# A change to a kernel

A Trainium2 kernel in raw Bass. Each change is traced through the code before it is run; then its result is given, and at the end why.

## The inputs

From the reference program:

~~~python
D_MODEL = 1024
BATCH = 1
SEQ = 256
DEPTH = 2
N_MIXERS = 2
N_POOL_LAYERS = (DEPTH + 1) // 2
N_MOBA_LAYERS = DEPTH // 2
POOL_WINDOWS = (2, 4, 8, 16)
N_POOL_GROUPS = len(POOL_WINDOWS)
POOL_GROUP = D_MODEL // N_POOL_GROUPS
HEAD_DIM = 64
N_HEADS = D_MODEL // HEAD_DIM
MOBA_BLOCK = 256
MOBA_TOPK = 3
Q_CHUNK = 128
NUM_BUCKETS = 32
MAX_DISTANCE = 1024
D_FF = 4 * D_MODEL
EPS = 1e-6
DEPTH_2 = 1
N_META = 16
GDN_HEADS = D_MODEL // 256
GDN_DK = 128
GDN_DV = 128
FOX_HEADS = D_MODEL // 128
FOX_DH = 64
D_MIX = GDN_HEADS * GDN_DV + FOX_HEADS * FOX_DH
CONV_K = 4
CHUNK = 64
BLOCK_Q = 128
D_FF_2 = -(-8 * D_MODEL // (3 * 256)) * 256
MASK_VALUE = -1e30
GDN_QKV = 2 * GDN_HEADS * GDN_DK + GDN_HEADS * GDN_DV
IN_SIZES = (GDN_HEADS * GDN_DK, GDN_HEADS * GDN_DK, GDN_HEADS * GDN_DV, GDN_HEADS * GDN_DV,
            GDN_HEADS, GDN_HEADS,
            FOX_HEADS * FOX_DH, FOX_HEADS * FOX_DH, FOX_HEADS * FOX_DH, FOX_HEADS)
D_IN = sum(IN_SIZES)
def setup_inputs(seed=0):
    out = dict(first_inputs(seed))
    for name, value in second_inputs(seed + 1).items():
        if name != "x":
            out[name + "_2"] = value
    return out
def setup_inputs(seed=0):
    import zlib
    import numpy as np
    out = dict(_drawn_inputs(seed))
    spreads = {}
    factors = {'norm_mix': 6.763,
     'norm_mlp': 3.533,
     'pool_scale': 3.283,
     'attn_norm_w_2': 3.532,
     'gdn_norm_w_2': 22.208,
     'ffn_norm_w_2': 12.621,
     'final_norm_w_2': 23.117,
     'fgate_b_2': 2.99}
    for name, (base, spread) in spreads.items():
        noise = np.random.default_rng([zlib.crc32(name.encode()), seed]).standard_normal(out[name].shape)
        drawn = base * np.exp(spread * noise) if base else spread * noise
        out[name] = __import__('jax').numpy.asarray(drawn.astype(out[name].dtype))
    for name, factor in factors.items():
        out[name] = (out[name] * factor).astype(out[name].dtype)
    return out
~~~

## The kernel

This version passes the check below. Parts that the changes do not touch are left out, as marked.

~~~python
import math
from contextlib import ExitStack
import numpy as np
import concourse.bass as bass
from concourse import mybir
F32 = mybir.dt.float32
F32R = mybir.dt.float32r
ALU = mybir.AluOpType
ACT = mybir.ActivationFunctionType
AX_X = mybir.AxisListType.X
P = 128
SEQ = 256
NM = SEQ // P
D = 1024
KD = D // P
META = 16
TT = META + SEQ
EPS = 1e-6
NEG = -1e30
R = 4
SLOT = 4096
# ... lines 22 to 25 left out
HEADS, DH = 16, 64
BUCKETS = 32
FH = 8
# ... lines 29 to 32 left out
N_POOL, N_MLP0, N_QKV, N_WO, N_MOD1, N_WO1, N_MLP1 = 4, 11, 41, 47, 48, 56, 57
MOD0_LOADS = [0, 1, 2, 3, 5, 6, 7, 8, 9, 10, 12, 13]
NMU, MUW = 8, 384
# ... lines 36 to 42 left out
def landed(n):
    s = slot_of(n)
    return s, 16 * len([i for i in range(n + 1) if slot_of(i) == s])
def build(nc, a, out):
    ctx = ExitStack()
    with ctx:
        def sb(name, shape, dt=F32):
            return ctx.enter_context(nc.sbuf_tensor(name, shape, dt))
        def sem(name):
            return ctx.enter_context(nc.semaphore(name))
        raw = sb("raw", [P, R, SLOT])
# ... lines 54 to 57 left out
        f_at = nc.sbuf_base
        hf = sb("hf", [P, KD, TT])
        H = sb("H", [P, KD, TT], F32R)
        L = sb("L", [P, KD, TT], F32R)
        gate = [sb(f"gate{i}", [P, D]) for i in range(2)]
        ident = sb("ident", [P, P])
        ones = sb("ones", [P, P])
        prow = sb("prow", [P, 2, P])
        pcol = sb("pcol", [P, 2, P])
# ... lines 67 to 83 left out
        ccol = sb("ccol", [P, 5, KD])
        modc = sb("modc", [P, 2, 48])
        mods = sb("mods", [P, 6, KD])
        stat = sb("stat", [P, 8, 4])
# ... lines 88 to 90 left out
        rsum = sb("rsum", [P, 32])
        rrec = sb("rrec", [P, 32])
# ... lines 93 to 95 left out
        def at(name, off_k, shape, dt=F32):
            n = int(np.prod(shape[1:]))
            w0 = int(off_k * 256)
            v = arena[0:shape[0], w0:w0 + n]
            if dt is not F32:
                v = v.bitcast(dt)
            if len(shape) == 3:
                v = v.rearrange("p (a b) -> p a b", a=shape[1])
            if len(shape) == 4:
                v = v.rearrange("p (a b c) -> p a b c", a=shape[1], b=shape[2])
            return v
        def fixed(base, name, off_k, shape):
            return nc.alloc_sbuf_tensor_at(name, shape, F32, offset=base + int(off_k * 1024))
        tok = at("tok", 0, [P, NM, D])
        act = at("act", 8, [P, 4, SEQ])
        relu = at("relu", 56, [P, 4, SEQ])
        zrow = sb("zrow", [1, P], mybir.dt.bfloat16)
# ... lines 113 to 131 stand in the diff
        yT = at("yT", 21.5, [P, 12, TT])
        fT = at("fT", 34.5, [P, 12, TT])
        zs = at("zs", 47.5, [P, NM, 512])
        masks = gate[0][:, :].rearrange("p (l c) -> p l c", l=8)
        ncT = at("ncT", 58, [FH, TT])
        cm0 = at("cm0", 8, [P, FH, META + P])
        cm1 = at("cm1", 12.75, [P, FH, TT])
        vt = fixed(f_at, "vt", 0, [P, NM, 512])
        vtm = fixed(f_at, "vtm", 4, [META, 512])
        t_f = fixed(f_at, "t_f", 6, [P, 2, 416])
        P_f = fixed(f_at, "P_f", 9.5, [P, 2, 416])
        PTa = at("PTa", 52, [P, 2, 384])
        PTb = at("PTb", 55.5, [META, 2, 256])
        rf = rsum
        k_t = fixed(f_at, "k_t", 4, [P, NM, GH, P])
        v_t = fixed(f_at, "v_t", 8, [P, NM, GH, P])
# ... lines 148 to 158 left out
        Kdm = fixed(w_at, "Kdm", 26, [META, GH, P])
        qsq = fixed(w_at, "qsq", 28, [P, NM, GH, P])
        DL = at("DL", 0, [P, NM, GH, P])
        E_ = at("E_", 4, [P, NM, GH, P])
        junk_o = fixed(f_at, "junk_o", 0, [P, NM * GH, P])
        Kd = at("Kd", 8, [P, NM, GH, P])
        R1 = at("R1", 12, [P, NM, GH, P])
        R2 = at("R2", 16, [P, NM, GH, P])
        QgT = at("QgT", 34.5, [P, NM, GH, P])
        Sst = at("Sst", 52, [P, GH, P])
        vn = at("vn", 54, [P, GH, P])
        um = at("um", 56, [META, GH, P])
        small = [at(f"small{i}", 58 + 0.25 * i, [P, GH, META]) for i in range(8)]
        Xm, dgm, TTm, Alm, Tm, DLm, Em, ATm = small
        ps = ctx.enter_context(nc.psum_tensor("ps", [P, 8, 512], F32))
# ... lines 174 to 181 stand in the diff
            r_done a_done th_done tl_done
            qkv_mm ev_act ev_dve s_mm t_set p_set pt_mm pt_ev o_mm o_ev rec_set out_st
            row_in xm_in sqm_done par2_in wsm_in mask_in made2 xp_done xnm_done mtr_done hfm_done
            sm_mm sm_set pj_mm pj_ev cv_ev vtm_ev on_sq ob_set conv silu_set tk_d tk_a nc_mm nc_set gs_mm gs_set bc_mm cm_raw cm_set
# ... lines 186 to 189 left out
        S = {n: sem(n) for n in NAMES.split()}
# ... lines 191 to 201 left out
        WIN_COLS = [0, 512, 1024, 1536, 2056, 2568, 3080]
        def before(n):
            return 16 * len([i for i in range(N_FFN) if slot_of(i) == n % R])
        def kview(s):
# ... lines 206 to 211 stand in the diff
            return sum(len(groups(i)) for i in range(1, lv)) + g
        block = ctx.enter_context(nc.Block())
        @block.sync
        def _(e):
            e.dma_start(prow[0:8, 1, :], a["c"].rearrange("b (r p) -> (b r) p", p=P)).then_inc(S["c_in"], 16)
            def load(slot, view, src):
                e.dma_start(view, src).then_inc(raw_in[slot], 16)
            def free_split(t):
                e.wait_ge(S["split_l"], 4 * t + 4)
            def load_mod0(u):
                n = MOD0_LOADS[u]
                if n >= R and n != 8:
                    e.wait_ge(S["mod_rd"], MOD0_LOADS.index(n - R) + 1)
                load(n % R, kview(n % R), wmod[0][:, :, 512 * u:512 * u + 512])
            load_mod0(0)
            e.dma_start(prow[0:96, 0, :], a["b_mod"].rearrange("l (r p) -> (l r) p", p=P)).then_inc(S["par_in"], 16)
            e.dma_start(prow[96:112, 0, :], a["norm_mix"].rearrange("l (r p) -> (l r) p", p=P)).then_inc(S["par_in"], 16)
            e.dma_start(prow[112:128, 0, :], a["norm_mlp"].rearrange("l (r p) -> (l r) p", p=P)).then_inc(S["par_in"], 16)
            e.dma_start(prow[8:16, 1, :], a["pool_scale"].rearrange("b (r p) -> (b r) p", p=P)).then_inc(S["par_in"], 16)
            e.dma_start(prow[16:24, 1, :], a["attn_norm_w_2"].rearrange("b (r p) -> (b r) p", p=P)).then_inc(S["par_in"], 16)
            e.dma_start(prow[24:32, 1, :], a["ffn_norm_w_2"].rearrange("b (r p) -> (b r) p", p=P)).then_inc(S["par_in"], 16)
            e.dma_start(prow[32:80, 1, :], a["conv_w_2"][0].rearrange("j (r p) -> (j r) p", p=P)).then_inc(S["par_in"], 16)
            e.dma_start(rb[0:BUCKETS, :], a["rel_bias"]).then_inc(S["rb_in"], 16)
            e.dma_start(oh[:, :], a["onehot"]).then_inc(S["oh_in"], 16)
            load_mod0(1)
            e.dma_start(x[:, :, :], a["x"][0].rearrange("(m p) d -> p m d", p=P)).then_inc(S["x_in"], 16)
            load_mod0(2)
            load_mod0(3)
            e.wait_ge(S["mod_rd"], 1)
# ... lines 241 to 245 left out
            e.wait_ge(S["mod_rd"], 7)
            load(N_MLP0 % R, kview(N_MLP0 % R), wup[0][:, :, 0:512])
            load_mod0(10)
            e.wait_ge(S["mod_rd"], 10)
# ... lines 250 to 255 left out
            with e.Fori(2, 8) as j:
# ... lines 257 to 260 left out
                for r in range(2):
                    e.wait_ge(S[("mod_acc", "mod_accb")[r]], (9, -1)[r] + j)
# ... lines 263 to 265 left out
            e.wait_ge(S["mod_accb"], 7)
            load(1, kview(1), wqkv[:, :, 0:512])
            e.wait_ge(S["mod_acc"], 17)
            load(0, kview(0), wqkv[:, :, 512:1024])
            for i in range(2, 7):
                free_split(T_QKV + (3 if i == 5 else i - 4))
                src = wqkv[:, :, 512 * i:512 * i + 512] if i < 6 else wo[:, :, 0:512]
                load(slot_of(N_QKV + i), kview(slot_of(N_QKV + i)), src)
            for u in range(NMU):
# ... lines 275 to 289 stand in the diff
                    s = (N_MLP1 + 1 + 2 * r) % R
                    load(s, kview(s), wup[1][:, :, bass.ds(512 * (2 * i + 1 + r), 512)])
                    free_split(T_MLP1 - 2 + 4 * i + 2 * r)
# ... lines 293 to 300 left out
            for i in range(9):
                if i == 0:
                    e.wait_ge(S["res_mul"], 12)
                    e.dma_start(gate[0][:, :], a["norm_final"].partition_broadcast(P)).then_inc(S["row_in"], 16)
                    e.wait_ge(S["t_set"], 2 * HEADS)
# ... lines 306 to 335 left out
            for m in range(NM):
                e.wait_ge(S["fin_set"], m + 1)
                e.dma_start(out[0, P * m:P * m + P, :], tok[:, m, :]).then_inc(S["out_st"], 16)
            e.wait_ge(S["out_st"], 16 * NM)
        @block.gpsimd
# ... lines 341 to 347 stand in the diff
            e.iota(inv16[:, :], [[1, 16]], base=1, channel_multiplier=0,
                   allow_small_or_imprecise_dtypes=True).then_inc(S["made"], 1)
            e.memset(zrow[:, :], 0.0).then_inc(S["made"], 1)
            e.memset(epsc[:, :], EPS).then_inc(S["made"], 1)
            e.wait_ge(S["made"], 6)
            e.memset(rb[BUCKETS:BUCKETS + 1, :], NEG).then_inc(S["made"], 1)
            e.wait_ge(S["f_sb"], 1)
            e.dma_start(scratch, ftab[:, :]).then_inc(S["f_out"], 16)
# ... lines 356 to 361 left out
            e.affine_select(out=wtri[:, :], in_=wtri[:, :], compare_op=ALU.is_ge, fill=0.0, base=-(META + P),
                            pattern=[[1, META + P + TT]], channel_multiplier=-1).then_inc(S["made2"], 1)
# ... lines 364 to 368 left out
            def residual():
                i = nres[0]
                nres[0] += 1
                for c in range(2):
                    e.wait_ge(S["res_mul"], 4 * i + c + 1)
                    e.tensor_tensor(x[:, 0, 512 * c:512 * c + 512], x[:, 0, 512 * c:512 * c + 512],
                                    tok[:, 0, 512 * c:512 * c + 512], ALU.add).then_inc(S["res_add"], 1)
            e.wait_ge(S["x_in"], 16)
# ... lines 377 to 385 left out
            e.wait_ge(S["f_out"], 16)
            e.dma_start(TB, bass.AP(tensor=scratch.tensor, offset=0, ap=[[1, P], [NDIST, HEADS], [1, SEQ]])
                        ).then_inc(S["tb_in"], 16)
            def gate_store(i, l, col, ready):
                e.wait_ge(S["mod_col"], ready)
                e.dma_start(gate_rows[i].rearrange("(r p) -> p r", p=P), modc[:, l, col:col + 8],
# ... lines 392 to 397 left out
            gate_store(0, 0, 40, 12)
            squares(3)
            gate_load(0, 1)
# ... lines 401 to 406 stand in the diff
            gate_load(2, 1)
            residual()
            with e.Fori(8, 16) as j:
                squares(j)
            residual()
            e.wait_ge(S["split_used"], 2 * T_WIN)
# ... lines 413 to 419 left out
            def bc(col, n, w):
                return col.unsqueeze(2).broadcast_to([n, GH, w])
            e.wait_ge(S["tk_d"], 8)
            e.wait_ge(S["split_used"], 2 * T_WIN + 2)
# ... lines 424 to 428 left out
            for i in range(2):
# ... lines 430 to 434 left out
                e.affine_select(out=cm1[:, hs, :], in_=cm1[:, hs, :], compare_op=ALU.is_ge, fill=NEG, base=META + P,
                                pattern=[[0, 4], [-1, TT]], channel_multiplier=1).then_inc(S["cm_set"], 1)
# ... lines 437 to 501 left out
        def _(e):
# ... lines 503 to 541 left out
            def to_hf(scale=None, shift=None):
                i = nfm[0]
                nfm[0] += 1
                for k in range(KD):
                    e.wait_ge(S["tr_done"], 4 * i + k // 2 + 1)
                    src = ps[:, 4 + k // 2, (k % 2) * SEQ:(k % 2 + 1) * SEQ]
                    if scale is None:
                        ins = e.activation(hf[:, k, META:TT], src, ACT.Copy)
                    elif shift is None:
                        ins = e.activation(hf[:, k, META:TT], src, ACT.Copy, scale=scale[:, k:k + 1])
                    else:
                        ins = e.activation(hf[:, k, META:TT], src, ACT.Identity,
                                           scale=scale[:, k:k + 1], bias=shift(k))
                    ins.then_inc(S["hf_done"], 1)
# ... lines 556 to 578 left out
            for g in range(4):
                e.wait_ge(S["pool_chain"], 4 + g + 1)
                e.activation(H[:, 2 * g:2 * g + 2, META:TT], hf[:, 2 * g:2 * g + 2, META:TT], ACT.Copy
                             ).then_inc(S["hs_h"], 1)
# ... lines 583 to 608 left out
            to_hf(mods[:, 2], lambda k: modc[:, 1, k:k + 1])
            split(T_QKV, *landed(N_QKV), cols=True, qs=(2, 3))
            for i in range(6):
# ... lines 612 to 615 left out
                if i < 4:
                    e.wait_ge(S["split_used"], 2 * (T_QKV + i) + 1)
                else:
                    e.wait_ge(S["qkv_mm"], i - 3)
                b = 2 * (i % 4)
                if i < 4:
# ... lines 622 to 628 stand in the diff
            for h in range(HEADS):
                for m in range(NM):
                    c0, w = ((256, 128), (0, 256))[m]
                    e.wait_ge(S["t_set"], 2 * h + m + 1)
# ... lines 633 to 643 stand in the diff
            e.wait_ge(S["mods_set"], 4)
            to_hf(mods[:, 3], lambda k: modc[:, 1, 24 + k:25 + k])
            split(T_MLP1, *landed(N_MLP1), cols=True, qs=(2, 3))
            for b in range(2):
# ... lines 648 to 658 left out
            e.activation(tokm, xm, ACT.Square, accum_out=stat[0:META, 0, NM:NM + 1]).then_inc(S["sqm_done"], 1)
            e.wait_ge(S["sqm_done"], 1)
            e.activation(stat[0:META, 1, NM:NM + 1], stat[0:META, 0, NM:NM + 1], ACT.Sqrt, scale=1.0 / D,
                         bias=epsc[0:META, :]).then_inc(S["sqm_done"], 1)
# ... lines 663 to 667 left out
            for i in range(7):
# ... lines 669 to 672 left out
                if i == 3:
# ... lines 674 to 680 left out
                    e.activation(tks[:, 3, :, :], tks[:, 2, :, :], ACT.Ln, bias=ones[:, 0:1]).then_inc(S["tk_a"], 1)
                    for m in range(NM):
                        e.wait_ge(*((S["pj_mm"], 7) if m == 0 else (S["split_used"], 2 * t + 2)))
                        e.activation(zs[:, m, :], ps[:, m, :], ACT.Copy).then_inc(S["pj_ev"], 1)
# ... lines 685 to 688 left out
                for c in range(4):
                    e.wait_ge(*((S["pj_mm"], pj + c // 2 + 1) if c % 2 == 0 else (S["split_used"], 2 * t + c // 2 + 1)))
                    if i == 0 and c == 0:
                        e.wait_ge(S["made2"], 7)
                    if i < 3:
                        blk = 4 * i + c
# ... lines 695 to 725 left out
            for h in range(FH + 1):
                if h < FH:
                    for m in range(NM):
                        c0, w = ((TT, META + P), (0, TT))[m]
# ... lines 730 to 732 left out
                        e.activation(P_f[:, h % 2, c0:c0 + w], t_f[:, h % 2, c0:c0 + w], ACT.Exp, scale=-1.0,
                                     bias=stat[:, 4 + m, h % 2:h % 2 + 1],
                                     accum_out=rf[:, FH * m + h:FH * m + h + 1]).then_inc(S["fp_set"], 1)
# ... lines 736 to 768 left out
            for m in range(NM):
                e.wait_ge(S["go_mm"], m + 1)
                for h in range(GH):
                    e.activation(junk_o[:, 4 * m + h, :], ps[:, m, P * h:P * h + P], ACT.Square,
                                 accum_out=onrm[:, 0, m, h:h + 1]).then_inc(S["on_sq"], 1)
# ... lines 774 to 819 left out
        def _(e):
            e.wait_ge(S["ptr"], 1)
            e.tensor_copy(ccol[:, 4, :], ps[:, 7, 256:264]).then_inc(S["cc_set"], 1)
            e.wait_ge(S["c_e"], 1)
            e.tensor_scalar(ccol[:, 2, :], ccol[:, 1, :], 1.0, None, ALU.add).then_inc(S["c_s"], 1)
            e.wait_ge(S["c_s"], 1)
            e.reciprocal(ccol[:, 3, :], ccol[:, 2, :]).then_inc(S["c_s"], 1)
            e.wait_ge(S["c_s"], 2)
            e.tensor_tensor(ccol[:, 0, :], ccol[:, 3, :], ccol[:, 4, :], ALU.mult).then_inc(S["c_s"], 1)
            e.wait_ge(S["cpad_z"], 1)
            e.wait_ge(S["c_s"], 3)
            e.tensor_copy(cpad[:, :, 0], ccol[:, 0, :]).then_inc(S["cpad_set"], 1)
            nch = [0]
            def mod_sum(u):
                n = MOD0_LOADS[u]
                e.wait_ge(raw_in[n % R], landed(n)[1])
                if u >= 2:
                    e.wait_ge(S["mod_mm"], u - 1)
                w, dst = kview(n % R), acc[:, u % 2, :]
                for k in range(KD):
                    if k == 0:
                        ins = e.tensor_scalar(dst, w[:, k, :], ccol[:, 0, k:k + 1], None, ALU.mult)
                    else:
                        e.wait_ge(S["mod_chain"], nch[0])
                        ins = e.scalar_tensor_tensor(out=dst, in0=w[:, k, :], scalar=ccol[:, 0, k:k + 1],
                                                     in1=dst, op0=ALU.mult, op1=ALU.add)
                    if k < KD - 1:
                        nch[0] += 1
                        ins.then_inc(S["mod_chain"], 1)
                    else:
                        ins.then_inc(S["mod_acc" if u < 11 else "mod_accb"], 1)
            def mod_cols(u0, u1):
                e.wait_ge(S["mod_mm"], u1)
                e.tensor_tensor(modc[:, 0, 4 * u0:4 * u1], ps[:, 2, 4 * u0:4 * u1], pcol[:, 0, 4 * u0:4 * u1], ALU.add
                                ).then_inc(S["mod_col"], u1 - u0)
            def mod_halves(j, r, ks):
                base = nch[0] + 14 * (j - 2)
                for k in ks:
                    for hb in range(2):
                        w, dst = kview(hb), acc[:, hb, 256 * r:256 * r + 256]
                        if k == 0:
                            e.wait_ge(raw_in[hb], 16 * (j + 3))
                            if hb == 0:
                                e.wait_ge(S["mod_mm"], 9 + j)
                            ins = e.tensor_scalar(dst, w[:, 0, 0:256], ccol[:, 0, 0:1], None, ALU.mult)
                        else:
                            e.wait_ge(S["mod_chain"], base + 2 * k - 1 + hb)
# ... lines 867 to 887 stand in the diff
                    dst, b = modc[:, 1, 4 * j - 8:4 * j - 4], pcol[:, 0, 48 + 4 * j - 8:48 + 4 * j - 4]
                else:
                    dst, b = modc[:, 1, bass.ds(4 * j - 8, 4)], pcol[:, 0, bass.ds(48 + 4 * j - 8, 4)]
                e.tensor_tensor(dst, ps[:, 6, 0:4], b, ALU.add).then_inc(S["mod_col"], 1)
            e.wait_ge(S["ptr"], 2)
            e.tensor_copy(pcol[:, 0, :], ps[:, 7, 0:P]).then_inc(S["pcopied"], 1)
            e.tensor_copy(pcol[:, 1, 0:80], ps[:, 7, P:P + 80]).then_inc(S["pcopied"], 1)
            e.wait_ge(S["made"], 7)
            e.reciprocal(inv16[:, :], inv16[:, :]).then_inc(S["c_s"], 1)
            Z0 = META - 8
            for w in range(2):
                e.memset(win[w][:, :, Z0:META], 0.0).then_inc(S["c_s"], 1)
            e.memset(hf[:, :, Z0:META], 0.0).then_inc(S["c_s"], 1)
            e.wait_ge(S["c_s"], 7)
            e.wait_ge(S["pcopied"], 2)
            def scale_cols(i, l, w, sec):
                e.scalar_tensor_tensor(out=mods[:, i, :], in0=modc[:, l, 8 * sec:8 * sec + 8], scalar=1.0,
                                       in1=pcol[:, 0, w:w + 8], op0=ALU.add, op1=ALU.mult).then_inc(S["mods_set"], 1)
            ngate = [0]
            def gate_diag(col):
                for k in range(KD):
                    e.tensor_scalar(diag[:, k, :], ident[:, :], col[:, k:k + 1], None, ALU.mult).then_inc(S["gate_diag"], 1)
# ... lines 910 to 916 left out
            def rstd(m):
# ... lines 918 to 920 left out
                e.reciprocal(stat[:, 2, m:m + 1], stat[:, 1, m:m + 1]).then_inc(S["rstd_done"], 1)
                e.wait_ge(S["rstd_done"], i + 1)
            def normalise_tile(m):
                rstd(m)
                e.tensor_scalar(tok[:, m, :], x[:, m, :], stat[:, 2, m:m + 1], None, ALU.mult).then_inc(S["xn_done"], 1)
            def normalise():
# ... lines 927 to 937 stand in the diff
                    e.tensor_tensor(L[:, s, c0:TT], hf[:, s, c0:TT], H[:, s, c0:TT].bitcast(F32), ALU.subtract
                                    ).then_inc(S["hs_l"], 1)
            def split(t, slot, cols=False, words=SLOT, qs=range(4)):
                pw = words // 4
                for q in qs:
                    e.wait_ge(S["split_h"], 4 * t + q + 1)
                    hb = q // 2
                    if cols:
                        src = raw[:, slot, 0:words].rearrange("p (k n) -> p k n", n=512)[
# ... lines 947 to 949 left out
                    else:
                        src = raw[:, slot, q * pw:(q + 1) * pw]
                        o, i1 = (w[:, hb, (q % 2) * pw:(q % 2 + 1) * pw] for w in (wl, wh))
                    e.tensor_tensor(o, src, i1.bitcast(F32), ALU.subtract).then_inc(S["split_l"], 1)
            nr = [0]
            def residual(g, made, done, b=0, then=None):
                i = nr[0]
                nr[0] += 1
                e.wait_ge(*made)
# ... lines 959 to 962 left out
                def add(c):
                    e.wait_ge(S["res_mul"], 4 * i + 3 + c)
                    e.tensor_tensor(x[:, 1, 512 * c:512 * c + 512], x[:, 1, 512 * c:512 * c + 512],
                                    tok[:, 1, 512 * c:512 * c + 512], ALU.add).then_inc(S["res_add1"], 1)
# ... lines 967 to 976 left out
            def mlp_low(it, buf):
                for b in range(2):
                    e.wait_ge(S["th_done"], 2 * it + b + 1)
                    e.wait_ge(S["a_done"], 2 * it + b + 1)
                    e.tensor_tensor(aTl[buf][:, 2 * b:2 * b + 2, :], act[:, 2 * b:2 * b + 2, :],
                                    aTh[buf][:, 2 * b:2 * b + 2, :].bitcast(F32), ALU.subtract).then_inc(S["tl_done"], 1)
# ... lines 983 to 1000 left out
            for g in range(4):
                w = 2 ** (g + 1)
                sums, ks = win[g % 2], slice(2 * g, 2 * g + 2)
# ... lines 1004 to 1016 left out
            e.tensor_tensor(mods[:, 4, :], modc[:, 0, 16:24], pcol[:, 1, 8:16], ALU.mult).then_inc(S["pg_set"], 1)
# ... lines 1018 to 1036 left out
            e.wait_ge(S["mod_mm"], 12)
            e.tensor_tensor(modc[:, 0, 40:48], ps[:, 6, 0:8], pcol[:, 0, 40:48], ALU.add).then_inc(S["mod_col"], 2)
# ... lines 1039 to 1064 left out
            nch[0] += 14 * 6
            mod_cols1(7)
            e.wait_ge(S["mod_col"], 18)
# ... lines 1068 to 1070 left out
            split_h()
            split(T_QKV, landed(N_QKV)[0], cols=True, qs=(2, 3))
            for i in range(6):
                split(T_QKV + i + 1, landed(N_QKV + i + 1)[0], cols=(i < 3), qs=(0, 1))
                e.wait_ge(S["split_used"], 2 * (T_QKV + i) + 2)
                b = 2 * (i % 4) + 1
                if i < 4:
# ... lines 1078 to 1084 stand in the diff
                (s0, n0), (s1, n1) = v.ap
                return bass.AP(tensor=v.tensor, offset=v.offset + s1 * (n1 - 1), ap=[[s0, n0], [-s1, n1]])
            def scores(h):
                for m in range(NM):
                    c0, w = ((256, 128), (0, 256))[m]
# ... lines 1090 to 1096 stand in the diff
            def evac(h):
                e.wait_ge(S["pt_mm"], h + 1)
# ... lines 1099 to 1129 stand in the diff
            split_h()
            split(T_MLP1, landed(N_MLP1)[0], cols=True, qs=(2, 3))
            split(T_MLP1 + 1, landed(N_MLP1 + 1)[0], cols=True)
            mlp_low(8, 0)
# ... lines 1134 to 1149 left out
            e.reciprocal(stat[0:META, 2, NM:NM + 1], stat[0:META, 1, NM:NM + 1]).then_inc(S["sqm_done"], 1)
# ... lines 1151 to 1154 left out
            e.tensor_scalar(tokm, xm, stat[0:META, 2, NM:NM + 1], None, ALU.mult).then_inc(S["xnm_done"], 1)
            e.wait_ge(S["mtr_done"], 1)
            e.tensor_tensor(hf[:, :, 0:META], ps[:, 3, 0:KD * META].rearrange("p (k t) -> p k t", k=KD),
                            pcol[:, 1, 16:24].unsqueeze(2).broadcast_to([P, KD, META]), ALU.mult).then_inc(S["hfm_done"], 1)
# ... lines 1159 to 1161 left out
            def conv(i):
                for j in (2, 1, 0):
                    for c in range(4):
                        blk = 4 * i + c
                        if j == 2:
                            e.wait_ge(S["pj_ev"], blk + 1)
                        else:
                            e.wait_ge(S["conv"], 12 * i + 4 * (1 - j) + c + 1)
                        e.scalar_tensor_tensor(out=yT[:, blk, :], in0=gT[:, blk, j:j + TT],
                                               scalar=pcol[:, 1, 32 + 12 * j + blk:33 + 12 * j + blk],
                                               in1=yT[:, blk, :], op0=ALU.mult, op1=ALU.add).then_inc(S["conv"], 1)
            def gate_decays():
                e.wait_ge(S["tk_a"], 2)
                e.tensor_scalar(eb[:, 1], eb[:, 0], 1.0, None, ALU.add).then_inc(S["tk_d"], 1)
# ... lines 1176 to 1230 left out
            def key_factors():
                for s in range(3):
                    n, src = (META, dgm[0:META]) if s == 0 else (P, Al[:, s - 1])
                    e.wait_ge(S["dg_p"], s + 1)
                    e.tensor_reduce(nrm[0:n, 0, 1, s, :], src, AX_X, ALU.add).then_inc(S["kn_set"], 1)
                e.wait_ge(S["kn_set"], 3)
                e.tensor_scalar(nrm[:, 2, 1], nrm[:, 0, 1], EPS, None, ALU.add).then_inc(S["f_set"], 1)
                e.wait_ge(S["f_set"], 1)
                e.reciprocal(nrm[:, 2, 0], nrm[:, 2, 1]).then_inc(S["f_set"], 1)
# ... lines 1240 to 1244 left out
            def first_inverse():
                for g in range(3):
                    e.wait_ge(S["al_p"], g + 1)
                    if g < 2:
                        e.tensor_tensor(TT_[:, g], ident[:, :].unsqueeze(1).broadcast_to([P, GH, P]), Al[:, g],
                                        ALU.subtract).then_inc(S["t0_set"], 1)
                    else:
                        e.tensor_tensor(TTm[0:META], ident[0:META, 0:META].unsqueeze(1).broadcast_to([META, GH, META]),
                                        Alm[0:META], ALU.subtract).then_inc(S["t0_set"], 1)
            decayed(AT, 0)
            for h in range(FH + 2):
# ... lines 1256 to 1261 left out
                if h < FH:
                    e.wait_ge(S["fs_mm"], h + 1)
                    e.wait_ge(S["cm_set"], 2 if h < 4 else 4)
                    for m in range(NM):
                        c0, w = ((TT, META + P), (0, TT))[m]
                        if h >= 2:
                            e.wait_ge(S["fp_set"], 2 * (h - 2) + m + 1)
                        e.tensor_tensor_reduce(out=t_f[:, h % 2, c0:c0 + w], in0=ps[:, 4 + h % 2, c0:c0 + w],
                                               in1=(cm0, cm1)[m][:, h, :], scale=-float(DH) ** -0.5, scalar=3e38,
                                               op0=ALU.add, op1=ALU.min,
                                               accum_out=stat[:, 4 + m, h % 2:h % 2 + 1]).then_inc(S["ft_set"], 1)
# ... lines 1273 to 1276 left out
                        e.tensor_copy(vt[:, m, :], ps[:, 6 + m, :]).then_inc(S["vt_ev"], 1)
                if h == 2:
                    key_factors()
                if h == 7:
# ... lines 1281 to 1287 stand in the diff
                                ps[:, m, :].rearrange("p (h d) -> p h d", h=FH),
                                rrec[:, FH * m:FH * m + FH].unsqueeze(2).broadcast_to([P, FH, DH]), ALU.mult
                                ).then_inc(S["fo_ev"], 1)
            for m in range(NM):
                e.wait_ge(S["gt_mm"], m + 1)
                e.tensor_copy(k_t[:, m], hv(2 + m)).then_inc(S["gt_d"], 1)
            for lv in range(1, 7):
                for g in groups(lv):
                    e.wait_ge(S["z_mm"], count(lv, g) + 1)
                    if g < 2:
                        last = e.tensor_tensor(TT_[:, g], TT_[:, g], hv(6 + g), ALU.subtract)
                        if lv < 6:
                            last = e.tensor_tensor(T_[:, g], T_[:, g], hv(3 + g), ALU.subtract)
# ... lines 1301 to 1306 left out
            e.tensor_scalar(coef[:, 3, 1:3, :], ps[:, 3, 0:8].rearrange("p (m h) -> p m h", m=NM), EPS, EPS * P,
                            ALU.add, ALU.mult).then_inc(S["q_set"], 1)
# ... lines 1309 to 1311 left out
            def out_bias(m):
                e.wait_ge(S["on_sq"], 5 * m + 4)
                e.scalar_tensor_tensor(out=onrm[:, 1, m, :], in0=onrm[:, 0, m, :], scalar=1.0 / P, in1=coef[:, 3, 1 + m, :],
                                       op0=ALU.mult, op1=ALU.add).then_inc(S["ob_set"], 1)
# ... lines 1316 to 1318 left out
            for m in range(NM):
                e.wait_ge(S["ws_mm"], m + 1)
                e.wait_ge(S["u_ev"], m + 2)
                e.tensor_tensor(vn, u[:, m], hv(6), ALU.subtract).then_inc(S["vn_set"], 1)
# ... lines 1323 to 1394 left out
        def _(e):
# ... lines 1396 to 1415 left out
            def mod_mm(u):
# ... lines 1417 to 1429 left out
            def feature_major(ready, free=()):
                for s, v in free:
                    e.wait_ge(s, v)
                for m in range(NM):
                    e.wait_ge(*ready[m])
                    for k in range(KD):
                        ins = e.transpose(ps[:, 4 + k // 2, (k % 2) * SEQ + P * m:(k % 2) * SEQ + P * m + P],
                                          tok[:, m, P * k:P * k + P], ident[:, :])
                        if m == 1 and k % 2:
                            ins.then_inc(S["tr_done"], 1)
# ... lines 1440 to 1593 left out
            ins.then_inc(S["mod_mm"], 2)
            down(1, 1, T_MLP0 + 4)
            def mods_layer1(j, r):
                e.wait_ge(S["mod_acc"], 10 + j)
                e.wait_ge(S["mod_accb"], j)
                e.wait_ge(S["mod_col"], 10 + j)
# ... lines 1600 to 1602 left out
                ins.then_inc(S["mod_mm"], 1)
# ... lines 1604 to 1614 left out
            e.wait_ge(S["mod_col"], 18)
# ... lines 1616 to 1618 left out
            for i in range(6):
                t = T_QKV + i
                b = 2 * (i % 4)
                if i >= 4:
                    e.wait_ge(S["ev_act"], i - 3)
                    e.wait_ge(S["ev_dve"], i - 3)
                for hb in range(2):
                    half(t, hb)
                    if i < 4:
                        w = [q[:, hb, :].rearrange("p (k n) -> p k n", k=KD) for q in (wh, wl)]
                        for c in range(2):
                            for k in range(KD):
                                parts(k)
                                for n, (xa, wb) in enumerate(PASSES):
                                    ins = e.matmul(ps[:, b + hb, SEQ * c:SEQ * c + SEQ], w[wb][:, k, P * c:P * c + P],
                                                   (H, L)[xa][:, k, META:TT], start=(k == 0 and n == 0),
                                                   stop=(k == KD - 1 and n == 2))
                    else:
                        ins = rows_half(hb, b, "qkv_mm")
                    ins.then_inc(S["split_used"], 1)
            e.wait_ge(S["ev_act"], 6)
# ... lines 1640 to 1692 stand in the diff
            up(8, T_MLP1)
            with e.Fori(0, 3) as i:
                for r in range(2):
                    up(9 + 2 * i + r, T_MLP1 + 1 + 4 * i + 2 * r)
# ... lines 1697 to 1700 left out
            feature_major(xn_ready())
            e.wait_ge(S["xnm_done"], 1)
            e.wait_ge(S["res_mul"], 16)
            for k in range(KD):
                ins = e.transpose(ps[:, 3, META * k:META * k + META], tokm[:, P * k:P * k + P], ident[0:META, 0:META])
# ... lines 1706 to 1798 left out
            def fox_scores(h):
                blk = h // 2
# ... lines 1801 to 2020 left out
~~~

## The check

Each version is built for the chip and then run in the instruction-level simulator with its race detector on. The run must end, and the outputs must be finite and agree with the reference within bounds. A version can fail by a data race, a semaphore race, a deadlock, NaN or inf, wrong values, a read of memory that it has not written, or a refusal by the build. The simulator fills memory that was never written with NaN and refuses most reads of bytes that still belong to an earlier tile. The race detector takes semaphore waits and drains, with what follows from them, as order. Queue order serves between TensorE's matmuls and transposes, except in the row-tile case below; on another engine it does not order a compute instruction's write after an earlier compute instruction's read, whatever the distance. It also counts as data races, when nothing orders them, two engines on one PSUM bank and 32-partition quadrant, reads included; two matmuls from different row tiles of one tiling mode into one bank and quadrant; and two Pool instructions in which different Q7 cores both read or both write the same 16 partitions, the cores being counted from each operand's start partition. A wait on an engine's compute instruction covers its earlier compute instructions. Most reads of SBUF or PSUM bytes last written under another tensor's name are refused, padding included.

## Change 1, to the kernel above

~~~diff
--- before.py
+++ after.py
@@ -113,19 +113,20 @@
         aTh = [nc.alloc_sbuf_tensor_at(f"aTh{i}", [P, 4, SEQ], F32R, offset=arena_at + (12 + 8 * i) * 1024) for i in range(2)]
         aTl = [nc.alloc_sbuf_tensor_at(f"aTl{i}", [P, 4, SEQ], F32R, offset=arena_at + (16 + 8 * i) * 1024) for i in range(2)]
         acc = at("acc", 48, [P, 2, 512])
-        accu = fixed(f_at, "accu", 0, [P, NMU, MUW])
         win = [at("win0", 8, [P, KD, TT]), at("win1", 17, [P, KD, TT])]
         TB = at("TB", 28, [P, HEADS, SEQ])
         diag = at("diag", 52, [P, KD, P])
-        cpad = at("cpad", 26, [P, KD, 32])
+        cpad = sb("cpad", [P, KD, 32])
         oh = at("oh", 44, [BUCKETS + 1, NDIST])
         ftab = at("ftab", 46, [HEADS, NDIST])
         qT = at("qT", 44, [P, KD, SEQ])
         kT = at("kT", 52, [P, KD, SEQ])
-        v_tok = at("v_tok", 8, [P, NM, D])
-        t_sc = at("t_sc", 16, [P, 4, 384])
-        P_sc = at("P_sc", 22, [P, 2, 384])
-        PT_sc = at("PT_sc", 25, [P, 2, 384])
+        vq = [at(f"vq{m}", 6 * m, [P, HEADS // 2, 192]) for m in range(NM)]
+        t_sc = at("t_sc", 12, [P, 4, 384])
+        P_sc = at("P_sc", 18, [P, 2, 384])
+        PT_sc = at("PT_sc", 21, [P, 2, 384])
+        orec = at("orec", 24, [P, SEQ])
+        acc1 = at("acc1", 25, [P, 2, MUW])
         xm = at("xm", 28, [META, D])
         tokm = at("tokm", 32, [META, D])
         gT = at("gT", 8, [P, 12, TT + 3])
@@ -174,8 +175,8 @@
         scratch = nc.dram_tensor("bias_rows", [HEADS, NDIST], F32).ap()
         gate_rows = nc.dram_tensor("gate_rows", [3, D], F32).ap()
         raw_in = [sem(f"raw_in{i}") for i in range(R)]
-        NAMES = """x_in c_in cc_set mod_accb mod_accu pg_set par_in rb_in oh_in f_out tb_in made ptr pcopied c_e c_s
-            cpad_z cpad_set mod_rd mod_chain mod_acc mod_mm mod_col split_h split_l split_used
+        NAMES = """x_in c_in cc_set mod_accb pg_set par_in rb_in oh_in f_out tb_in made ptr pcopied c_e c_s
+            cpad_z cpad_set vq_set mod1_row mod1_acc mod_rd mod_chain mod_acc mod_mm mod_col split_h split_l split_used
             gate_diag gate_mm gate_set gate_out gate_in mods_set f_mm f_sb
             sq_done rstd_done xn_done tr_done hf_done hs_h hs_l sc_chain
             pool_chain  res_mul res_add res_add1  y_done
@@ -206,6 +207,8 @@
             return raw[:, s, :].rearrange("p (k n) -> p k n", k=KD)
         def dview(s):
             return raw[:, s, :].rearrange("p (k n) -> p k n", k=4)
+        def v_pairs(m, c):
+            return vq[m][:, 4 * c:4 * c + 4, :].rearrange("p c (j d) -> p c j d", j=3)[:, :, 0:3:2, :]
         def groups(lv):
             return range(3) if lv <= 3 else range(2)
         def count(lv, g):
@@ -275,15 +278,15 @@
                 if u < R:
                     free_split(T_QKV + 3 + u)
                 else:
-                    e.wait_ge(S["mod_accu"], u - R + 1)
+                    e.wait_ge(S["mod1_row"], u - R + 1)
                 s = (N_MOD1 + u) % R
                 load(s, raw[:, s, 0:KD * MUW].rearrange("p (k n) -> p k n", k=KD),
                      wmod[1][:, :, 3 * D + MUW * u:3 * D + MUW * u + MUW])
-            e.wait_ge(S["mod_accu"], 5)
+            e.wait_ge(S["mod1_row"], 5)
             load(N_WO1 % R, kview(N_WO1 % R), wo[:, :, 512:1024])
-            e.wait_ge(S["mod_accu"], 6)
+            e.wait_ge(S["mod1_row"], 6)
             load(1, kview(1), wup[1][:, :, 0:512])
-            e.wait_ge(S["mod_accu"], NMU)
+            e.wait_ge(S["mod1_row"], NMU)
             with e.Fori(0, 3) as i:
                 for r in range(2):
                     free_split(T_MLP1 - 3 + 4 * i + 2 * r)
@@ -341,7 +344,7 @@
         def _(e):
             e.memset(ident[:, :], 0.0).then_inc(S["made"], 1)
             e.memset(ones[:, :], 1.0).then_inc(S["made"], 1)
-            e.memset(cpad, 0.0).then_inc(S["cpad_z"], 1)
+            e.memset(cpad[:, :, :], 0.0).then_inc(S["cpad_z"], 1)
             e.wait_ge(S["made"], 2)
             e.affine_select(out=ident[:, :], in_=ident[:, :], compare_op=ALU.not_equal, fill=1.0, base=0,
                             pattern=[[-1, P]], channel_multiplier=1).then_inc(S["made"], 1)
@@ -401,6 +404,9 @@
             with e.Fori(4, 8) as j:
                 squares(j)
             residual()
+            e.wait_ge(S["qkv_mm"], 1)
+            for m in range(NM):
+                e.memset(vq[m][:, :, 64:128], 1.0).then_inc(S["vq_set"], 1)
             gate_store(1, 1, 16, 18)
             gate_load(1, 0)
             gate_store(2, 1, 40, 19)
@@ -622,7 +628,7 @@
                     dst = (qT, kT)[i // 2][:, 4 * (i % 2):4 * (i % 2) + 2, :]
                     e.activation(dst, ps[:, b, :].rearrange("p (k t) -> p k t", k=2), ACT.Copy).then_inc(S["ev_act"], 1)
                 else:
-                    e.activation(v_tok[:, 0, 512 * (i - 4):512 * (i - 3)], ps[:, b, :], ACT.Copy).then_inc(S["ev_act"], 1)
+                    e.activation(v_pairs(0, i - 4), ps[:, b, :].rearrange("p (c j d) -> p c j d", c=4, j=2), ACT.Copy).then_inc(S["ev_act"], 1)
                 if i < 4:
                     next_half(0)
                 next_half(1)
@@ -633,11 +639,13 @@
                     if h >= 2 and m == 0:
                         e.wait_ge(S["pt_mm"], h - 1)
                     e.activation(P_sc[:, h % 2, c0:c0 + w], t_sc[:, h % 4, c0:c0 + w], ACT.Exp, scale=-1.0,
-                                 bias=stat[:, 4 + m, h % 4:h % 4 + 1],
-                                 accum_out=rsum[:, (h // 4) * 8 + m * 4 + h % 4:(h // 4) * 8 + m * 4 + h % 4 + 1]
-                                 ).then_inc(S["p_set"], 1)
-            e.wait_ge(S["mod_mm"], 19)
-            to_hf()
+                                 bias=stat[:, 4 + m, h % 4:h % 4 + 1]).then_inc(S["p_set"], 1)
+                if h % 2:
+                    r = h // 2
+                    e.wait_ge(S["mod1_row"], r + 1)
+                    if r >= 2:
+                        e.wait_ge(S["mod_mm"], 18 + r - 1)
+                    e.activation(acc1[:, r % 2, :], ps[:, 7, 0:MUW], ACT.Copy).then_inc(S["mod1_acc"], 1)
             split(T_WO + 1, *landed(N_WO1))
             stats(3)
             split(T_MLP1, *landed(N_MLP1), cols=True, qs=(0, 1))
@@ -867,21 +875,6 @@
                             ins = e.scalar_tensor_tensor(out=dst, in0=w[:, k, 0:256], scalar=ccol[:, 0, k:k + 1],
                                                          in1=dst, op0=ALU.mult, op1=ALU.add)
                         ins.then_inc(S["mod_chain"] if k < KD - 1 else S[("mod_acc", "mod_accb")[hb]], 1)
-            def mod_unit(u, ks):
-                w = raw[:, (N_MOD1 + u) % R, 0:KD * MUW].rearrange("p (k n) -> p k n", k=KD)
-                for k in ks:
-                    if k == 0:
-                        e.wait_ge(raw_in[(N_MOD1 + u) % R], landed(N_MOD1 + u)[1])
-                        ins = e.tensor_scalar(accu[:, u, :], w[:, 0, :], ccol[:, 0, 0:1], None, ALU.mult)
-                    else:
-                        e.wait_ge(S["mod_chain"], nch[0])
-                        ins = e.scalar_tensor_tensor(out=accu[:, u, :], in0=w[:, k, :], scalar=ccol[:, 0, k:k + 1],
-                                                     in1=accu[:, u, :], op0=ALU.mult, op1=ALU.add)
-                    if k < KD - 1:
-                        nch[0] += 1
-                        ins.then_inc(S["mod_chain"], 1)
-                    else:
-                        ins.then_inc(S["mod_accu"], 1)
             def mod_cols1(j):
                 e.wait_ge(S["mod_mm"], 11 + j)
                 if isinstance(j, int):
@@ -927,11 +920,12 @@
                 for m in range(NM):
                     normalise_tile(m)
             nhf = [0]
+            direct = [0]
             def split_h(c0=META):
                 i = nhf[0]
                 nhf[0] += 1
                 for b in range(4):
-                    e.wait_ge(S["hf_done"], 8 * i + 2 * b + 2)
+                    e.wait_ge(S["hf_done"], 8 * (i - direct[0]) + 2 * b + 2)
                     s = slice(2 * b, 2 * b + 2)
                     e.tensor_copy(H[:, s, c0:TT], hf[:, s, c0:TT]).then_inc(S["hs_h"], 1)
                     e.wait_ge(S["hs_h"], 4 * i + b + 1)
@@ -1078,7 +1072,7 @@
                     dst = (qT, kT)[i // 2][:, 4 * (i % 2) + 2:4 * (i % 2) + 4, :]
                     e.tensor_copy(dst, ps[:, b, :].rearrange("p (k t) -> p k t", k=2)).then_inc(S["ev_dve"], 1)
                 else:
-                    e.tensor_copy(v_tok[:, 1, 512 * (i - 4):512 * (i - 3)], ps[:, b, :]).then_inc(S["ev_dve"], 1)
+                    e.tensor_copy(v_pairs(1, i - 4), ps[:, b, :].rearrange("p (c j d) -> p c j d", c=4, j=2)).then_inc(S["ev_dve"], 1)
                 split(T_QKV + i + 1, landed(N_QKV + i + 1)[0], cols=(i < 3), qs=(2, 3))
             e.wait_ge(S["tb_in"], 16)
             def backwards(v):
@@ -1090,7 +1084,7 @@
                     e.wait_ge(S["s_mm"], h + 1)
                     if h >= 4:
                         e.wait_ge(S["p_set"], 2 * (h - 4) + m + 1)
-                    e.tensor_tensor_reduce(out=t_sc[:, h % 4, c0:c0 + w], in0=ps[:, 4 + h % 4, c0:c0 + w],
+                    e.tensor_tensor_reduce(out=t_sc[:, h % 4, c0:c0 + w], in0=ps[:, 4 + h % 3, c0:c0 + w],
                                            in1=backwards(TB[:, h, 0:w]), scale=-float(DH) ** -0.5, scalar=3e38,
                                            op0=ALU.add, op1=ALU.min,
                                            accum_out=stat[:, 4 + m, h % 4:h % 4 + 1]).then_inc(S["t_set"], 1)
@@ -1099,31 +1093,34 @@
                 if h >= 2:
                     e.wait_ge(S["o_mm"], h - 1)
                 e.tensor_copy(PT_sc[:, h % 2, :], ps[:, 2 + h % 2, 0:384]).then_inc(S["pt_ev"], 1)
-            def norm_o(g):
-                e.wait_ge(S["p_set"], 8 * g + 8)
-                e.reciprocal(rrec[:, 8 * g:8 * g + 8], rsum[:, 8 * g:8 * g + 8]).then_inc(S["rec_set"], 1)
+            wo0 = 4 * nhf[0]
+            nhf[0] += 1
+            direct[0] += 1
+            def output(g):
+                lo, hi = (slice(0, DH), slice(DH, P)) if g % 2 == 0 else (slice(DH, P), slice(0, DH))
+                e.wait_ge(S["o_mm"], g + 1)
+                e.reciprocal(orec[lo, :], ps[hi, g % 2, 0:SEQ]).then_inc(S["rec_set"], 1)
                 e.wait_ge(S["rec_set"], g + 1)
-                e.wait_ge(S["o_mm"], 4 * g + 4)
-                e.tensor_tensor(tok[:, :, 256 * g:256 * g + 256].rearrange("p m (h d) -> p m h d", h=4),
-                                ps[:, g % 2, :].rearrange("p (m h d) -> p m h d", m=2, h=4),
-                                rrec[:, 8 * g:8 * g + 8].rearrange("p (m h) -> p m h", m=2).unsqueeze(3)
-                                .broadcast_to([P, 2, 4, DH]), ALU.mult).then_inc(S["o_ev"], 1)
+                e.tensor_tensor(hf[lo, g // 2, META:TT], ps[lo, g % 2, 0:SEQ], orec[lo, :], ALU.mult).then_inc(S["o_ev"], 1)
+                if g % 4 == 3:
+                    s = slice(g // 2 - 1, g // 2 + 1)
+                    e.wait_ge(S["o_ev"], g + 1)
+                    e.tensor_copy(H[:, s, META:TT], hf[:, s, META:TT]).then_inc(S["hs_h"], 1)
+                    e.wait_ge(S["hs_h"], wo0 + g // 4 + 1)
+                    e.tensor_tensor(L[:, s, META:TT], hf[:, s, META:TT], H[:, s, META:TT].bitcast(F32), ALU.subtract
+                                    ).then_inc(S["hs_l"], 1)
             e.wait_ge(S["split_used"], 2 * T_WO)
             for h in range(HEADS + 3):
                 if 2 <= h < HEADS + 2:
                     evac(h - 2)
                 if h < HEADS:
                     scores(h)
-                    mod_unit(h // 2, range(4 * (h % 2), 4 * (h % 2) + 4))
-                if h >= 6 and (h - 6) % 4 == 0:
-                    norm_o((h - 6) // 4)
-            e.wait_ge(S["mod_mm"], 19)
-            e.tensor_tensor(modc[:, 1, 24:48], ps[:, 4, 0:24], pcol[:, 0, 72:96], ALU.add).then_inc(S["mod_col"], 1)
+                if h >= 3:
+                    output(h - 3)
+            e.wait_ge(S["mod_mm"], 18 + NMU)
+            e.tensor_tensor(modc[:, 1, 24:48], ps[:, 7, MUW:MUW + 24], pcol[:, 0, 72:96], ALU.add).then_inc(S["mod_col"], 1)
             e.wait_ge(S["mod_col"], 19)
             scale_cols(3, 1, 120, 4)
-            e.wait_ge(S["s_mm"], HEADS)
-            e.wait_ge(S["o_ev"], 4)
-            split_h()
             split(T_WO + 1, landed(N_WO + 1)[0])
             residual(0, (S["gate_in"], 32), [(y, 6), (y, 7), (used, 2 * T_WO + 2), (used, 2 * T_WO + 4)], then=normalise_tile)
             split(T_MLP1, landed(N_MLP1)[0], cols=True, qs=(0, 1))
@@ -1281,7 +1278,7 @@
                     first_inverse()
             e.wait_ge(S["fp_set"], 2 * FH)
             e.reciprocal(rrec[:, 0:2 * FH], rf[:, 0:2 * FH]).then_inc(S["rec_set"], 1)
-            e.wait_ge(S["rec_set"], 5)
+            e.wait_ge(S["rec_set"], HEADS + 1)
             e.wait_ge(S["fo_mm"], FH)
             for m in range(NM):
                 e.tensor_tensor(tok[:, m, 512:1024].rearrange("p (h d) -> p h d", h=FH),
@@ -1640,53 +1637,60 @@
             e.wait_ge(S["ev_dve"], 6)
             def scores(h):
                 blk = h // 2
-                if h >= 4:
-                    e.wait_ge(S["t_set"], 2 * (h - 3) + 2)
+                if h >= 2:
+                    e.wait_ge(S["t_set"], 2 * (h - 2) + 2)
                 for d in range(2):
                     r = slice(DH * d, DH * d + DH)
-                    e.matmul(ps[:, 4 + (h + d) % 4, 0:SEQ], qT[r, blk, P:SEQ], kT[r, blk, :], start=True, stop=True)
+                    e.matmul(ps[:, 4 + (h + d) % 3, 0:SEQ], qT[r, blk, P:SEQ], kT[r, blk, :], start=True, stop=True)
                 for d in range(2):
                     r = slice(DH * d, DH * d + DH)
-                    ins = e.matmul(ps[:, 4 + (h + d) % 4, SEQ:SEQ + P], qT[r, blk, 0:P], kT[r, blk, 0:P],
+                    ins = e.matmul(ps[:, 4 + (h + d) % 3, SEQ:SEQ + P], qT[r, blk, 0:P], kT[r, blk, 0:P],
                                    start=True, stop=True)
                 ins.then_inc(S["s_mm"], 2)
-            def unit_sum(u):
-                e.wait_ge(S["t_set"], 2 * 12 + 2)
-                e.wait_ge(S["mod_accu"], u + 1)
-                for c in range(3 * u, 3 * u + 3):
-                    ins = e.matmul(ps[:, 4, c:c + 1], accu[:, u, P * (c % 3):P * (c % 3) + P], ones[:, 0:1],
+            def mod1_rows(u):
+                e.wait_ge(raw_in[(N_MOD1 + u) % R], landed(N_MOD1 + u)[1])
+                w = raw[:, (N_MOD1 + u) % R, 0:KD * MUW].rearrange("p (k n) -> p k n", k=KD)
+                for k in range(KD):
+                    g = 32 * (k % 4)
+                    ins = e.matmul(ps[g:g + 32, 7, 0:MUW], cpad[:, k, :], w[:, k, :], start=(k < 4), stop=(k >= 4))
+                ins.then_inc(S["mod1_row"], 1)
+            def mod1_sums(u):
+                e.wait_ge(S["mod1_acc"], u + 1)
+                for c in range(3):
+                    ins = e.matmul(ps[:, 7, MUW + 3 * u + c:MUW + 3 * u + c + 1], acc1[:, u % 2, P * c:P * c + P], ones[:, 0:1],
                                    start=True, stop=True)
-                return ins
+                ins.then_inc(S["mod_mm"], 1)
+            e.wait_ge(S["vq_set"], 2)
             scores(0)
             for h in range(HEADS + 2):
-                if h % 2 == 0 and h + 2 < HEADS:
-                    scores(h + 2)
-                for u in {HEADS - 2: (0, 1), HEADS - 1: (2, 3), HEADS: (4, 5), HEADS + 1: (6,)}.get(h, ()):
-                    unit_sum(u)
                 g = h - 1
                 if 0 <= g < HEADS:
                     e.wait_ge(S["p_set"], 2 * g + 2)
                     if g >= 2:
                         e.wait_ge(S["pt_ev"], g - 1)
-                    for c in range(3):
-                        ins = e.transpose(ps[:, 2 + g % 2, P * c:P * c + P], P_sc[:, g % 2, P * c:P * c + P], ident[:, :])
+                    for c, c0 in enumerate((SEQ, 0, P)):
+                        ins = e.transpose(ps[:, 2 + g % 2, P * c:P * c + P], P_sc[:, g % 2, c0:c0 + P], ident[:, :])
                     ins.then_inc(S["pt_mm"], 1)
+                if h % 2 == 0 and h < HEADS:
+                    if h >= 2:
+                        mod1_sums(h // 2 - 1)
+                    mod1_rows(h // 2)
                 g = h - 2
                 if g >= 0:
                     e.wait_ge(S["pt_ev"], g + 1)
-                    if g >= 8 and g % 4 == 0:
-                        e.wait_ge(S["o_ev"], g // 4 - 1)
-                    o = ps[:, (g // 4) % 2, :].rearrange("p (m h d) -> p m h d", m=2, h=4)
-                    vv = v_tok[:, :, DH * g:DH * g + DH]
-                    e.matmul(o[:, 0, g % 4, :], PT_sc[:, g % 2, 256:384], vv[:, 0, :], start=True, stop=True)
-                    e.matmul(o[:, 1, g % 4, :], PT_sc[:, g % 2, 0:128], vv[:, 0, :], start=True, stop=False)
-                    e.matmul(o[:, 1, g % 4, :], PT_sc[:, g % 2, 128:256], vv[:, 1, :], start=False, stop=True
+                    if g >= 2:
+                        e.wait_ge(S["o_ev"], g - 1)
+                    c = slice(DH * (g % 2), DH * (g % 2) + P)
+                    o = ps[:, g % 2, :]
+                    e.matmul(o[:, 0:SEQ], vq[0][:, g // 2, c], PT_sc[:, g % 2, 0:SEQ], start=True, stop=False)
+                    e.matmul(o[:, P:SEQ], vq[1][:, g // 2, c], PT_sc[:, g % 2, SEQ:384], start=False, stop=True
                              ).then_inc(S["o_mm"], 1)
-            unit_sum(NMU - 1).then_inc(S["mod_mm"], 1)
-            e.wait_ge(S["mod_col"], 19)
-            feature_major([(S["o_ev"], 4)] * 2)
+                if h % 2 == 0 and h + 2 < HEADS:
+                    scores(h + 2)
+            mod1_sums(NMU - 1)
             fresh[0] = 12
             wo_out(T_WO)
+            e.wait_ge(S["mod_col"], 19)
             feature_major(xn_ready())
             open_y(S["res_mul"], 12)
             fresh[0] = 16
~~~

### Trace

1. The hunks in order.
 - Layout: `accu` goes. `cpad` becomes its own tensor. `vq` takes arena 0–12 KiB, `t_sc` 12, `P_sc` 18, `PT_sc` 21, `orec` 24, `acc1` 25–28.
 - Names: `vq_set`, `mod1_row` and `mod1_acc` replace `mod_accu`. `v_pairs` is new.
 - Sync: slot reuse now waits on `mod1_row`.
 - Pool: memset of the new `cpad` tensor, and the ones columns of `vq`.
 - ACT: V evacuation through `v_pairs`; Exp without a row sum; copy of bank 7 to `acc1`; one `to_hf` removed.
 - DVE: `mod_unit` removed, `direct` added, score banks 4–6, `output(g)` from banks 0/1 to `hf`/`H`/`L`, `mod_col` from bank 7, `split_h` removed, `rec_set` 17.
 - PE: new score, mod and output matmuls. One `feature_major` with its `o_ev` wait is removed, and `mod_col` 19 is awaited after `wo_out`.

2. Arena. `vq[m]` is 8·192·4 = 6144 bytes, so 0–6 and 6–12 KiB. `t_sc` is 6 KiB, `P_sc` and `PT_sc` 3 each, `orec` 1, `acc1` 3, ending at 28 where `TB` starts. The old `cpad` at 26 would lie under `acc1`, but it has moved. All `at` views share the arena tensor name. Growth is 1 KiB, and no total can be formed from the printed lines.

3. Do the Pool ones overwrite live `tok`? `qkv_mm` 1 is raised at PE unit 4, after the transposes that read `tok` and after the residual adds that fed them. Columns 64:128 are disjoint from `v_pairs` (j = 0 and 2). PE waits for `vq_set` 2, and for `ev_act` and `ev_dve` 6. Closed.

4. Score banks. Head h uses 4 + h%3. `scores(2)` writes banks 6 and 4; bank 4 was head 0's, and `t_set` ≥ 2 covers it. `scores(4)` writes 5 (head 1) and 6 (head 2), after `t_set` ≥ 6. `scores(14)` writes 6 (head 11) and 4 (head 12), after `t_set` ≥ 26. The two row tiles of a pair always go to different banks. Closed.

5. Values. PT columns now hold source columns 256:384, 0:128, 128:256: query tile 0 on key tile 0, query tile 1 on key tile 0, query tile 1 on key tile 1. The first matmul writes 0:256 from `vq[0]`; the second adds `vq[1]` into 128:256, whose bits are set. An even head's columns 0:128 are [v, ones], an odd head's 64:192 are [ones, v]. `lo` and `hi` pick them correctly. `reciprocal` reads PSUM only and moves 64 partitions by 64. The multiply has one PSUM input. Block g//2 and half g%2 match feature order.

6. Modulation. `mod1_rows(u)` sends k and k+4 to one quadrant, with start on k<4 only. Column 0 of `cpad` carries c and the rest is zero, so the ones-sum adds four quadrant rows. `mod1_sums(u-1)` runs before `mod1_rows(u)` and first waits `mod1_acc` u, so ACT has left bank 7. Its start clears bits and not data, and no accumulation is open. Columns 384:408 survive. `acc1[r%2]` reuse at r = 2 waits `mod_mm` 19, which is `mod1_sums(0)`; at r = 7 it waits 24, which is `mod1_sums(5)`. The final wait is 26 and is reached.

7. Is there a cycle? At trip 0 PE issues rows 0 and `scores(2)`. Trip 1 needs `p_set` 2. Trip 2 needs `p_set` 4, `mod1_acc` 1 (ACT after head 1, satisfied by rows 0), `pt_ev` 1 and `t_set` 6. DVE trip 2 does `evac(0)` on `pt_mm` 1, then head 2. A middle trip 8 needs `pt_ev` 7 (`evac(6)`, DVE trip 8, on `pt_mm` 7 from PE trip 7) and `o_ev` 5 (`output(4)`, DVE trip 7, on `o_mm` 5 from PE trip 6). At trip 17, `o_mm` 16 waits `o_ev` 14, which is `output(13)` in DVE trip 16. No cycle appears.

8. Slots. Units 4–7 wait `mod1_row` 1–4. WO1 in slot 0 waits 5 (u=4), slot 1 waits 6 (u=5), and slots 2 and 3 wait 8. Each increment follows PE's last read. Closed.

9. Counts. One `to_hf` and one `feature_major` disappear together, so `tr_done` stays matched. `hf_done` uses i − 1 afterwards. `hs_h` and `hs_l` still gain 4 in the attention stage. `rec_set` is 16 + 1. `orec` half reuse by `output(g+2)` waits `o_mm` g+3, whose matmul waited `o_ev` g+1. Closed.

10. Does `wo_out(T_WO)` have banks 0/1 free? The removed line `feature_major([(S["o_ev"], 4)] * 2)` held PE until the last normalisation had left them. Now PE's last such wait is `e.wait_ge(S["o_ev"], g - 1)` at g = 15, value 14: outputs 0–13 are finished. `output(14)` still reads bank 0, and `output(15)` bank 1.

11. Which banks does `wo_out` write? Its body is left out. The following `feature_major` fills banks 4–7, and DVE takes the result with `residual(0, ...)`, default `b=0`, over two token tiles of 1024 floats: four banks, hence 0–3.

12. Do its other waits cover outputs 14 and 15? `mod1_sums(7)` waits `mod1_acc` 8, an ACT copy after head 15's Exp, which says nothing of outputs 14 and 15. The T_WO weights were split before attention. Judging by `parts(k)` in the printed QKV loop and `fresh[0] = 12`, activations are awaited per k. For k = 0 and 1 this is the first `hs_l` step, made after `output(3)`. T_WO is split by rows, so its first half uses k = 0..3, needing only `output(7)`. Only k = 6, 7 depends on `output(15)`. The matmuls for k = 0 into bank 0 may therefore start while `output(14)` has yet to read it.

13. DVE side: `output(14)` and `output(15)` run in trips 17 and 18 and wait only for `o_mm` 15 and 16, which PE reaches before `wo_out`. Nothing orders the PE writes after those reads. The Trainium skill's PSUM page makes TensorE against VectorE in one bank and quadrant a collision.

14. Forecast: layout, arithmetic, slots and loop waits hold. The uncovered place is the handover of banks 0/1 from `output(14)`/`output(15)` to `wo_out`. A wait inside the unprinted `wo_out` could cover it, but the printed lines show none. The race detector should report it before any value comparison.

Verdict before the run: it fails with a data race (chance of passing: 27 in 100).

### Result

The version failed with a data race.

~~~text
PsumBankConflict: PSUM bank conflict (core 0): PE WRITE(ps) and the earlier DVE READ(ps) both use PSUM bank 0, partitions 64-95, and nothing orders them: the earlier instruction is DVE instruction #440 and engine PE is only synchronized with DVE instructions through #439.
Prior Instruction I-2745 : DVE Reciprocal wait:S[o_mm]>=15 out=[dt.float32@arena_set+6144:[[15360, 64], [1, 256]]] in=[dt.float32@ps_set+262144:[[4096, 64], [1, 256]]]  update:S[rec_set]++1
Current Instruction I-5779 :  PE Matmult wait:S[hs_l]>=13 out=[dt.float32@ps_set:[[4096, 128], [1, 512]]] in=[dt.float32r@wh_set:[[4096, 128], [1, 512]], dt.float32r@H_set+16:[[2176, 128], [1, 128]]] start_tensor_calc=True stop_tensor_calc=False tile_size=(128, 128) tile_position=(0, 0) 
~~~

## Trying a fix

Steps 10 to 13 found it. `Reciprocal` #440, waiting `o_mm` 15, is `output(14)` reading bank 0 from partition 64; the `Matmult` waiting `hs_l` 13, due after `output(3)`, is likely `wo_out`'s first. PE must wait for `o_ev` 16, which also covers bank 1.

~~~diff
--- before.py
+++ after.py
@@ -1689,4 +1689,5 @@
                     scores(h + 2)
             mod1_sums(NMU - 1)
+            e.wait_ge(S["o_ev"], HEADS)
             fresh[0] = 12
             wo_out(T_WO)
~~~

`o_ev` 16 follows the last DVE read of banks 0 and 1, reciprocals included. DVE reaches it with only `o_mm` 16 and `pt_mm` 16, both issued earlier by PE, so no cycle arises. Banks 2 and 3 are released by `pt_ev` 16, and bank 7 is not touched before `mod_col` 19. No space or count changes. The risk left is a later fault in the unprinted parts, or a value error that the race hid. Chance of passing: 77 in 100.

The patched version passed the check.

The run confirms that the patch cures the race; it was not run on a chip. The early blocks' projection can no longer overlap the last two outputs, and the message shows only a read of bank 0, whose two reads by `output(14)` `o_ev` 15 would cover. "PE must wait for `o_ev` 16" is too strong: `hs_l` 16 would also do. "with only `o_mm` 16 and `pt_mm` 16" is false: DVE also waits `s_mm` and `p_set`. PE raises `s_mm` 16 and has waited for `p_set` 32 before the new line, so these waits close no cycle. Bank 7 staying untouched guesses at `wo_out`'s left-out body.

## Why change 1 failed

The rule comes from the check and from the Trainium skill's PSUM page: two engines on one bank and quadrant need an order between them, reads included. Before the change, `feature_major([(S["o_ev"], 4)] * 2)` gave it, as PE waited there for the last normalisation. On a chip that page gives PSUM_COLLISION and wrong read data, and a matmul that ran before the reads could also overwrite the numerator or denominator.

The trace in hindsight. The forecast was right. Steps 10 to 13 decided it.

One phrase is false. Step 13 says the outputs "wait only for `o_mm` 15 and 16"; the code also waits `rec_set` 15 and 16, and `output(15)` further waits `o_ev` 16 and `hs_h`. All of these are DVE's own increments, so the finding stands.

Steps 11 and 12 rested on the left-out body of `wo_out`. The message settles the k = 0 case. The patched version, one line apart, settles for the simulator the closings of steps 2 to 9. Step 13 also speaks of both outputs where only the `output(14)` half is shown. For `output(15)` on bank 1 the printed lines do not decide, since a left-out `hs_l` 16 wait before the first write there would cover it; the added wait covers it either way.

To carry over. When a change removes a stage whose wait also released PSUM banks, list the last reader of each of those banks and check that the bank's next TensorE write is still ordered after it, by whatever wait. A per-block wait on its input operands can be met many heads earlier.
